# Two-layer trunk with a chunked recurrence, two attentions and gated feed-forward

A Trainium2 kernel in raw Bass, and a series of changes to it. Each change is traced through the code, then its result is given.

The kernel runs DEPTH = 2 layers in a hardware loop on each engine over a 1024-wide, 256-token activation kept in SBUF. The sync queue streams weight units into a ring of three slots in raw, GpSimd issues the DMAs for the modulation weights, and TensorE multiplies each unit into PSUM banks. ScalarE empties banks through Copy, Sigmoid and other functions, while VectorE does the norms, the token shift, the recurrence's elementwise steps, softmax scaling and the residual updates. The large buffer proj holds 28 tiles of 257 columns, column 0 standing for the token before the first, and its first eight tiles are reused as the recurrence buffer hP. Counting semaphores such as unit_done, feat_ok, gate_ok, mod_ok and rk_ev, with thresholds computed from the layer index, order hand-overs between engines.

## The inputs

The reference program's inputs, by name, type and shape:

~~~text
x: float32 [1, 256, 1024]
c: float32 [1, 1024]
positions: int32 [1, 256]
norm1_g: float32 [2, 1024]
norm2_g: float32 [2, 1024]
w_ada: float32 [2, 1024, 6144]
b_ada: float32 [2, 6144]
w_in: float32 [2, 1024, 6952]
mu_shift: float32 [2, 1792]
rw_w_up: float32 [2, 64, 512]
rw_w0: float32 [2, 512]
rw_a_up: float32 [2, 64, 512]
rw_a0: float32 [2, 512]
rw_g_up: float32 [2, 128, 512]
rw_k_k: float32 [2, 512]
rw_k_a: float32 [2, 512]
rw_r_k: float32 [2, 512]
rw_gn_w: float32 [2, 512]
rw_gn_b: float32 [2, 512]
rw_vres_down: float32 [1, 1024, 32]
rw_vres_mu: float32 [1, 32]
rw_vres_up: float32 [1, 32, 512]
rw_v0: float32 [1, 512]
fox_b_f: float32 [2, 8]
mla_q_norm_g: float32 [2, 256]
mla_w_q_up: float32 [2, 256, 768]
mla_kv_norm_g: float32 [2, 256]
mla_w_kv_up: float32 [2, 256, 1024]
w_branch: float32 [2, 3, 512, 1024]
w_o: float32 [2, 1024, 1024]
ffn_w_up: float32 [2, 1024, 5632]
ffn_conv_w: float32 [2, 3, 5632]
ffn_conv_b: float32 [2, 5632]
ffn_w_down: float32 [2, 2816, 1024]
final_g: float32 [1024]
~~~

## The kernel

This version passes the check below. Parts that the changes do not touch are left out, as marked.

~~~python
from contextlib import ExitStack
import concourse.bass as bass
from concourse import mybir
F32 = mybir.dt.float32
I32 = mybir.dt.int32
ALU = mybir.AluOpType
ACT = mybir.ActivationFunctionType
AX = mybir.AxisListType
P = 128
D_MODEL, SEQ, DEPTH = 1024, 256, 2
KT = D_MODEL // P
TB = SEQ // P
H, HD = 8, 64
NOPE, ROPE = 64, 32
D_FF = 2816
FT = D_FF // P
CHUNK = 64
NCH = SEQ // CHUNK
UNIT = 2048
RING = 3
T_R, T_K, T_V, T_WA, T_GL, T_MIX, T_MQ, T_MKV, T_FQ, T_FK = 0, 4, 8, 12, 13, 14, 15, 17, 19, 23
N_FEAT = 27
U_FEAT, U_FV, U_LORA, U_QUP, U_KVUP = 0, 14, 16, 17, 18
U_GATE, U_BR, U_WO, U_FF = 19, 31, 37, 41
N_UNITS = U_FF + 3 * (FT // 2)
SLOT_UNITS = [len(range(s, N_UNITS, RING)) for s in range(RING)]
C_N1, C_N2, C_BADA, C_MU, C_W0, C_A0, C_V0 = 0, 8, 16, 64, 78, 82, 86
C_KK, C_KA, C_RK, C_GW, C_GB, C_MIX, C_MQ, C_MKV, C_FLAG = 90, 94, 98, 102, 106, 110, 111, 113, 115
C_CW, C_CB = 120, 252
N_PAR = 296
LEVELS = [2, 4, 8, 16, 32]
K_ID, K_ONES, K_BLK = 0, 128, 384
K_MS, K_MI, K_ML, K_N2T, K_N2, K_OFF = 512, 640, 768, 896, 1024, 1152
K_CAUS, K_RST, K_TRIG, K_FG = 1792, 2048, 2304, 2308
N_CON = 2316
NEG = -1e30
RSQ_E = 0.6065306597126334
TWO_PI = 6.283185307179586
PI2_A, PI2_B = 6.28125, 0.0019350051879882812
PI2_C = TWO_PI - PI2_A - PI2_B
MAGIC = 12582912.0
ADA_UNITS = 16
LOW = ["ready", "ksq", "bonus"]
# ... lines 44 to 56 left out
RK = {n: i + 1 for i, n in enumerate(rk_names())}
N_MM = len(RK) - 1
N_EV = len(RK) + 1
def bass_trunk(nc, xT, cT, pos, par, con, wada, ws, out):
    ctx = ExitStack()
    with ctx:
        def sb(name, shape, dt=F32):
            return ctx.enter_context(nc.sbuf_tensor(name, shape, dt))
        sems = {}
        def sem(name):
            sems[name] = ctx.enter_context(nc.semaphore(name))
            return sems[name]
# ... lines 69 to 71 left out
        sq = sb("sq", [P, KT, SEQ])
        proj = sb("proj", [P, 28, SEQ + 1])
        vf = sb("vf", [P, TB, 512])
        y = sb("y", [P, 12, SEQ])
# ... lines 76 to 91 left out
        def wk(at, *shape):
            n = 1
            for s in shape:
                n *= s
            v = work[:, at:at + n]
            if len(shape) == 1:
                return v
            if len(shape) == 2:
                return v.rearrange("p (a b) -> p a b", a=shape[0])
            return v.rearrange("p (a b c) -> p a b c", a=shape[0], b=shape[1])
# ... lines 102 to 120 left out
        gT = y[0:64, 4:12, :].rearrange("p a t -> p (a t)").rearrange("p (q h c) -> p q h c", q=NCH, h=H)
        hP = proj[0:64, 0:8, :].rearrange("p a t -> p (a t)")[:, 0:NCH * H * HD].rearrange("p (q h c) -> p q h c", q=NCH, h=H)
        st = sb("st", [64, NCH - 1, H, HD])
        pc = sb("pc", [64, NCH, H])
# ... lines 125 to 148 left out
        ps = ctx.enter_context(nc.psum_tensor("ps", [P, 8, 512], F32))
        def unit_at(layer, u):
            return layer * N_UNITS + u + 1 + RING
        def mm_at(layer, name):
            return layer * N_MM + RK[name] - 1
        def ev_at(layer, name):
            return layer * N_EV + RK[name]
        def two(bank):
            return ps[:, bank, :].rearrange("p (a t) -> p a t", a=2)
        def four(bank):
            return ps[:, bank, :].rearrange("p (a t) -> p a t", a=4)
        def span(bank):
            return ps[:, bank:bank + 2, :].rearrange("p b (a t) -> p (b a) t", a=2)
        landed = [sem(f"landed{s}") for s in range(RING)]
        unit_done = sem("unit_done")
        loaded = sem("loaded")
        ada_in = [sem("ada_in0"), sem("ada_in1")]
        ada_used = sem("ada_used")
        mod_ps = sem("mod_ps")
        mod_ok = sem("mod_ok")
        trig_r = sem("trig_r")
        trig_ok = sem("trig_ok")
        csig_ok = sem("csig_ok")
        dv = sem("dv")
        passed = sem("passed")
        sq_ok = sem("sq_ok")
        ss_ps = sem("ss_ps")
        rec_ok = sem("rec_ok")
        rt_ok = sem("rt_ok")
        h_ok = sem("h_ok")
        feat_ok = sem("feat_ok")
        fv_ok = sem("fv_ok")
        shift_ok = sem("shift_ok")
        tanh_ok = sem("tanh_ok")
        rk_mm = sem("rk_mm")
        rk_ev = sem("rk_ev")
        lora_ok = sem("lora_ok")
        cum_ok = sem("cum_ok")
        exp_ok = sem("exp_ok")
        lat_ok = sem("lat_ok")
        up_ps = sem("up_ps")
        up_ok = sem("up_ok")
# ... lines 191 to 201 left out
        o_ok = sem("o_ok")
        gate_ok = sem("gate_ok")
        br_ok = sem("br_ok")
        x_ok = sem("x_ok")
        cv_ok = sem("cv_ok")
        cv2_ok = sem("cv2_ok")
        si_ok = sem("si_ok")
        act_ok = sem("act_ok")
        dn_ps = sem("dn_ps")
        fin_ok = sem("fin_ok")
        out_ok = sem("out_ok")
        N_FF = FT
        N_IT = FT // 2
        ident = cn[:, K_ID:K_ID + P]
        ones = cn[:, K_ONES:K_ONES + P]
        blk = cn[:, K_BLK:K_BLK + P]
        block = ctx.enter_context(nc.Block())
        def alone(eng):
            eng.sem_inc(passed, 1)
        @block.sync
        def _(sp):
            for dst, src in ((cn[:, :], con), (parall[:, :, :], par), (cc[:, :], cT), (x[:, :, :], xT),
                             (posi[:, :], pos)):
                sp.dma_start(dst, src).then_inc(loaded, 16)
            def load(layer, u):
                lag = {0: 2, 1: 2}.get(u, RING)
                sp.wait_ge(unit_done, layer * N_UNITS + u + RING - lag + 1)
                sp.dma_start(raw[:, u % RING, :], ws[bass.ds(layer * N_UNITS + u, 1), :, :].rearrange("a p n -> (a p) n")
                             ).then_inc(landed[u % RING], 16)
            with sp.Fori(0, DEPTH) as layer:
                n3 = (N_UNITS // RING) * RING
                for u in range(RING):
                    load(layer, u)
                with sp.Fori(1, N_UNITS // RING) as i:
                    for s in range(RING):
                        sp.wait_ge(unit_done, layer * N_UNITS + i * RING + s + 1)
                        sp.dma_start(raw[:, s, :], ws[bass.ds(layer * N_UNITS + i * RING + s, 1), :, :]
                                     .rearrange("a p n -> (a p) n")).then_inc(landed[s], 16)
                for u in range(n3, N_UNITS):
                    load(layer, u)
            sp.wait_ge(fin_ok, 1)
            sp.dma_start(out, h[:, :, :]).then_inc(out_ok, 16)
            sp.wait_ge(out_ok, 16)
        @block.gpsimd
        def _(pool):
            def third(t):
                for k in range(ADA_UNITS):
                    pool.wait_ge(ada_used, t * ADA_UNITS + k + 1)
                    alone(pool)
                    pool.dma_start(ada[:, k % 2, :], wada[bass.ds(t * (ADA_UNITS // 2) + k // 2, 1), :, k % 2 * 1024:(k % 2 + 1) * 1024]
                                   .rearrange("a p n -> (a p) n")).then_inc(ada_in[k % 2], 16)
            third(0)
            with pool.Fori(0, DEPTH) as layer:
                pool.wait_ge(fl_cum, layer + 1)
                alone(pool)
                pool.dma_start(fa[0:1, :, :].rearrange("p h t -> p (h t)"), fcum).then_inc(fl_dma, 16)
                pool.dma_start(fb[1:2, :, :].rearrange("p h t -> p (h t)"), fneg).then_inc(fl_dma, 16)
                for j in range(3):
                    third(layer * 3 + j + 1)
        @block.scalar
        def _(a):
            a.wait_ge(loaded, 16 * 5)
            a.activation(csig[:, :], cc[:, :], ACT.Sigmoid).then_inc(csig_ok, 1)
            a.wait_ge(trig_r, 1)
            a.activation(trig[:, :], trig[:, :], ACT.Sin).then_inc(trig_ok, 1)
            with a.Fori(0, DEPTH) as l:
                def norm(k, src, n):
                    a.wait_ge(rec_ok, l * 4 + k)
                    a.activation(rsl[:, 0, :], rt[:, :], ACT.Sqrt).then_inc(rt_ok, 1)
                norm(1, None, None)
                with a.Fori(0, 7) as i:
                    for j in range(2):
                        a.wait_ge(unit_done, unit_at(l, i * 2 + j))
                        a.activation(proj[:, bass.ds(i * 4 + 2 * j, 2), 1:SEQ + 1], two(j), ACT.Copy).then_inc(feat_ok, 1)
                for u in range(2):
                    a.wait_ge(unit_done, unit_at(l, U_FV + u))
                    a.activation(vf[:, :, u * 256:(u + 1) * 256], two(u), ACT.Copy).then_inc(fv_ok, 1)
                a.wait_ge(shift_ok, l + 1)
                a.activation(tw[0:64, :], proj[0:64, T_WA, 1:], ACT.Tanh).then_inc(tanh_ok, 1)
                a.activation(tw[64:128, :], proj[64:128, T_WA, 1:], ACT.Copy).then_inc(tanh_ok, 1)
                a.activation(wk(256, 256), proj[:, T_GL, 1:], ACT.Sigmoid).then_inc(tanh_ok, 1)
                a.wait_ge(unit_done, unit_at(l, U_LORA))
                for m in range(4):
# ... lines 285 to 319 left out
                for n in range(2 * H):
                    scale = HD ** -0.5 if n < H else (NOPE + ROPE) ** -0.5
                    a.wait_ge(s_ok, l * 2 * H + n + 1)
                    if n >= 2:
# ... lines 324 to 336 left out
                with a.Fori(0, 4) as i:
                    for j in range(3):
                        a.wait_ge(unit_done, unit_at(l, U_GATE + i * 3 + j))
                        a.activation(gates[:, bass.ds(i * 6 + 2 * j, 2), :], two(j), ACT.Sigmoid).then_inc(gate_ok, 1)
                norm(4, None, None)
                with a.Fori(0, N_IT) as i:
# ... lines 343 to 355 left out
        def _(v):
            count = [0]
            base = [0]
            def step(ins, layer=None):
                ins.then_inc(dv, 1)
                count[0] += 1
                v.wait_ge(dv, base[0] + count[0])
            def rms_scale(nth, src, n, dst_eps):
                v.wait_ge(ss_ps, nth)
                step(v.tensor_scalar(rs[:, :], ps[:, 0, 0:SEQ], 1.0 / n, dst_eps, ALU.mult, ALU.add))
                v.reciprocal(rt[:, :], rs[:, :]).then_inc(rec_ok, 1)
                v.wait_ge(rt_ok, nth)
            def ada_third(t, dst):
                for k in range(ADA_UNITS):
                    v.wait_ge(ada_in[k % 2], 16 * (t * (ADA_UNITS // 2) + k // 2 + 1))
                    half = acc[:, k % 2 * 1024:(k % 2 + 1) * 1024]
                    if k < 2:
                        if not (isinstance(t, int) and t == 0):
                            v.wait_ge(mod_ps, t)
                        v.tensor_scalar(half, ada[:, k % 2, :], cc[:, 0:1], None, ALU.mult).then_inc(ada_used, 1)
                    else:
                        v.wait_ge(ada_used, t * ADA_UNITS + k - 1 + 2)
                        v.scalar_tensor_tensor(half, ada[:, k % 2, :], cc[:, k // 2:k // 2 + 1], half,
                                               ALU.mult, ALU.add).then_inc(ada_used, 1)
            def mod_third(t, dst, bias):
                v.wait_ge(mod_ps, t + 1)
                v.tensor_tensor(dst, ps[:, 7, 0:16], bias, ALU.add).then_inc(mod_ok, 1)
                v.wait_ge(mod_ok, t + 1)
            v.sem_inc(unit_done, RING)
            v.sem_inc(ada_used, 2)
            v.sem_inc(act_ok, 2)
            v.sem_inc(feat_ok, 2)
            v.sem_inc(gate_ok, 3)
            v.memset(v1st[:, :, :], 0.0)
            v.memset(proj[:, :, 0:1], 0.0)
            v.wait_ge(loaded, 16 * 5)
            v.wait_ge(csig_ok, 1)
            step(v.tensor_tensor(cc[:, :], cc[:, :], csig[:, :], ALU.mult))
            step(v.tensor_copy(sq[:, 0, :], posi[:, :]))
            step(v.tensor_scalar(sq[:, 0, :], sq[:, 0, :], cn[:, K_TRIG:K_TRIG + 1], None, ALU.mult))
            step(v.tensor_scalar(sq[:, 1, :], sq[:, 0, :], 1.0 / TWO_PI, cn[:, K_TRIG + 1:K_TRIG + 2], ALU.mult, ALU.add))
            step(v.tensor_scalar(sq[:, 2, :], sq[:, 1, :], MAGIC, None, ALU.add))
            step(v.tensor_scalar(sq[:, 1, :], sq[:, 2, :], MAGIC, None, ALU.subtract))
            for c in (PI2_A, PI2_B, PI2_C):
                step(v.scalar_tensor_tensor(sq[:, 0, :], sq[:, 1, :], -c, sq[:, 0, :], ALU.mult, ALU.add))
            step(v.tensor_scalar(sq[:, 0, :], sq[:, 0, :], cn[:, K_TRIG + 2:K_TRIG + 3], None, ALU.add))
            v.tensor_scalar(trig[:, :], sq[:, 0, :], -3.1415925, 3.1415925, ALU.max, ALU.min).then_inc(trig_r, 1)
            v.wait_ge(trig_ok, 1)
            step(v.tensor_scalar(trig[:, :], trig[:, :], cn[:, K_TRIG + 3:K_TRIG + 4], None, ALU.mult))
            ada_third(0, None)
            mod_third(0, mod[:, 0:16], parall[:, 0, C_BADA:C_BADA + 16])
            pre = count[0]
            count[0] = 0
            with v.Fori(0, DEPTH) as l:
                base[0] = l * N_DV + pre
                step(v.tensor_copy(pr[:, :], parall[:, bass.ds(l, 1), :]))
                def norm(nth, g_col, sc_col, sh_col):
                    v.tensor_scalar(gain[:, :], mod[:, sc_col:sc_col + KT], 1.0, None, ALU.add)
                    v.tensor_tensor(sq[:, :, :], x[:, :, :], x[:, :, :], ALU.mult).then_inc(sq_ok, 1)
                    v.wait_ge(sq_ok, nth)
                    step(v.tensor_tensor(gain[:, :], gain[:, :], pr[:, g_col:g_col + KT], ALU.mult))
                    rms_scale(nth, None, D_MODEL, 1e-6)
                    step(v.tensor_tensor(sq[:, :, :], x[:, :, :],
                                         rsl[:, 0:1, :].broadcast_to([P, KT, SEQ]), ALU.mult))
                    for k in range(KT):
                        v.tensor_scalar(h[:, k, :], sq[:, k, :], gain[:, k:k + 1], mod[:, sh_col + k:sh_col + k + 1],
                                        ALU.mult, ALU.add).then_inc(h_ok, 1)
                norm(l * 4 + 1, C_N1, 8, 0)
                v.wait_ge(feat_ok, l * 14 + 16)
                for t0 in range(0, 15, 5):
                    v.tensor_tensor(sq[:, 0:5, :], proj[:, t0:t0 + 5, 0:SEQ], proj[:, t0:t0 + 5, 1:SEQ + 1],
                                    ALU.subtract).then_inc(dv, 1)
                    count[0] += 1
                    v.wait_ge(dv, base[0] + count[0])
                    for t in range(t0, t0 + 5):
                        r0, r1 = (32, 64) if t == T_MIX else (0, P)
                        mu = pr[r0:r1, C_MIX:C_MIX + 1] if t == T_MIX else pr[:, C_MU + t:C_MU + t + 1]
                        ins = v.scalar_tensor_tensor(proj[r0:r1, t, 1:SEQ + 1], sq[r0:r1, t - t0, :], mu,
                                                     proj[r0:r1, t, 1:SEQ + 1], ALU.mult, ALU.add)
                        if t == t0 + 4 and t != T_MIX:
                            step(ins)
                ins.then_inc(shift_ok, 1)
                v.wait_ge(shift_ok, l + 1)
                rr, kx, vx = (proj[:, t:t + 4, 1:SEQ + 1] for t in (T_R, T_K, T_V))
                v.wait_ge(lora_ok, l + 1)
                flag = pr[:, C_FLAG:C_FLAG + 1]
# ... lines 442 to 491 left out
                def evac(ins, wait=True):
                    ins.then_inc(rk_ev, 1)
                    ev[0] += 1
                    v.wait_ge(rk_ev, l * N_EV + ev[0])
                def mask(at, n=4):
                    return cn[:, at:at + P].rearrange("p (a t) -> p a t", a=1).broadcast_to([P, n, P])
                for b in range(TB):
# ... lines 499 to 504 left out
                    for par_ in range(2):
# ... lines 506 to 518 left out
                        for i in range(len(LEVELS)):
# ... lines 520 to 522 left out
                            v.wait_ge(rk_ev, l * N_EV + ev[0])
                            if not last:
                                v.tensor_tensor(tt, tt, four(7), ALU.subtract)
                                v.tensor_tensor(loT, lbT, mask(K_OFF + (i + 1) * P), ALU.mult)
# ... lines 527 to 536 left out
                            q = 2 * b + c
                            hh = ps[0:64, 3 + c, 0:256].rearrange("p (m c) -> p m c", m=4)
                            g4 = ps[0:64, 5 + c, 0:256].rearrange("p (m c) -> p m c", m=4)
                            v.tensor_tensor(hP[:, q, par_::2, :], hh,
                                            pc[:, q, par_::2].rearrange("p (m o) -> p m o", o=1).broadcast_to([64, 4, 64]), ALU.mult)
                            ins = v.tensor_tensor(gT[:, q, par_::2, :],
                                                  cn[0:64, K_ID:K_ID + 64].rearrange("p (a t) -> p a t", a=1).broadcast_to([64, 4, 64]),
                                                  g4, ALU.subtract)
                        evac(ins)
                v.tensor_scalar(st[:, 0, :, :], hP[:, 0, :, :], -1.0, None, ALU.mult).then_inc(rk_ev, 1)
                ev[0] += 1
                v.wait_ge(rk_ev, l * N_EV + ev[0])
                for q in range(1, NCH - 1):
                    v.wait_ge(rk_mm, mm_at(l, f"st{q}"))
                    step(v.tensor_tensor(stn[0:64], ps[0:64, 7, :].rearrange("p (h c) -> p h c", h=H),
                                         pc[:, q, :].rearrange("p (m o) -> p m o", o=1).broadcast_to([64, H, 64]), ALU.mult))
                    evac(v.tensor_tensor(st[:, q, :, :], stn[0:64], hP[:, q, :, :], ALU.subtract))
                v.memset(proj[0:64, 0:8, 0:1], 0.0)
                ya = y[:, 0:4, :]
                v.wait_ge(rk_mm, mm_at(l, "y"))
                v.tensor_tensor(ya[:, :, CHUNK:], ya[:, :, CHUNK:], span(0)[:, :, CHUNK:], ALU.add).then_inc(rk_ev, 1)
                ev[0] += 1
                v.wait_ge(rk_ev, l * N_EV + ev[0])
                v.wait_ge(rk_mm, mm_at(l, "mean"))
                step(v.scalar_tensor_tensor(ya, span(2), -1.0 / HD, ya, ALU.mult, ALU.add))
                evac(v.tensor_tensor(tmp, ya, ya, ALU.mult))
                v.wait_ge(rk_mm, mm_at(l, "var"))
                step(v.tensor_scalar(tmp, span(4), 1.0 / HD, 64e-5, ALU.mult, ALU.add))
                v.reciprocal(tmp, tmp).then_inc(rk_ev, 1)
                v.wait_ge(exp_ok, l * 3 + 3)
                step(v.tensor_tensor(ya, ya, tmp, ALU.mult))
                for m in range(4):
                    ins = v.tensor_scalar(y[:, m, :], y[:, m, :], pr[:, C_GW + m:C_GW + m + 1],
                                          pr[:, C_GB + m:C_GB + m + 1], ALU.mult, ALU.add)
                step(ins)
                step(v.tensor_tensor(ya, ya, bon, ALU.add))
                step(v.tensor_tensor(ya, ya, gg, ALU.mult))
                for k, (t0, c0) in enumerate(((T_MQ, C_MQ), (T_MKV, C_MKV))):
                    src = proj[:, t0:t0 + 2, 1:SEQ + 1]
                    v.tensor_tensor(sq[:, 0:2, :], src, src, ALU.mult).then_inc(sq_ok, 1)
                    rms_scale(l * 4 + 2 + k, None, 256, 1e-6)
# ... lines 578 to 581 left out
                    v.wait_ge(lat_ok, l * 2 + k + 1)
                step(v.tensor_scalar(flog, proj[0:8, T_MIX, 1:SEQ + 1], pr[0:8, C_MIX:C_MIX + 1], None, ALU.add))
                step(v.tensor_scalar(fneg, flog, -1.0, None, ALU.mult))
                v.tensor_tensor(ft, flog, fneg, ALU.min).then_inc(fl_in, 1)
# ... lines 586 to 594 left out
                sin = trig[96:128, :].rearrange("p (a t) -> p a t", a=1)
                step(v.tensor_tensor(rtmp[:, 0, :], proj[96:128, T_MIX, 1:SEQ + 1], trig[96:128, :], ALU.mult))
                step(v.tensor_tensor(rtmp[:, 1, :], proj[64:96, T_MIX, 1:SEQ + 1], trig[64:96, :], ALU.mult))
                step(v.tensor_tensor(rtmp[:, 0, :], rtmp[:, 0, :], rtmp[:, 1, :], ALU.add))
                step(v.tensor_copy(kh[64:96, :, :], rtmp[:, 0:1, :].broadcast_to([32, H, SEQ])))
                v.wait_ge(unit_done, unit_at(l, U_QUP))
                for i in range(4):
                    v.tensor_tensor(rtmp[:, 2 * i:2 * i + 2, :], two(i)[96:128], sin.broadcast_to([32, 2, SEQ]), ALU.mult) if i else step(
                        v.tensor_tensor(rtmp[:, 2 * i:2 * i + 2, :], two(i)[96:128], sin.broadcast_to([32, 2, SEQ]), ALU.mult))
                    step(v.tensor_tensor(qh[64:96, 2 * i:2 * i + 2, :], two(i)[64:96], cos.broadcast_to([32, 2, SEQ]), ALU.mult))
                v.tensor_tensor(qh[64:96, :, :], qh[64:96, :, :], rtmp[:, :, :], ALU.add).then_inc(up_ok, 1)
                for n in range(2 * H):
                    scale = HD ** -0.5 if n < H else (NOPE + ROPE) ** -0.5
                    v.wait_ge(s_ps, l * 2 * H + n + 1)
                    if n >= 2:
                        v.wait_ge(p_ok, l * 2 * H + n - 1)
                    alone(v)
                    v.tensor_tensor_reduce(sc[:, n % 2, 0:128], ps[:, n % 2, 0:128], cn[:, K_CAUS + 128:K_CAUS + 256],
                                           1.0, NEG, ALU.add, ALU.max, mx[:, n % 2, 0:1])
                    step(v.tensor_tensor_reduce(sc[:, n % 2, 128:384], ps[:, n % 2, 128:384], cn[:, K_CAUS:K_CAUS + 256],
                                                1.0, NEG, ALU.add, ALU.max, mx[:, n % 2, 1:2]))
                    v.tensor_scalar(nb[:, n % 2, :], mx[:, n % 2, :], -scale, None, ALU.mult).then_inc(s_ok, 1)
                    v.wait_ge(p_ok, l * 2 * H + n + 1)
                    step(v.reciprocal(rd[:, n % 2, :], den[:, n % 2, :]))
                    v.tensor_scalar(pp[:, n % 2, 0:128], pp[:, n % 2, 0:128], rd[:, n % 2, 0:1], None, ALU.mult)
                    v.tensor_scalar(pp[:, n % 2, 128:384], pp[:, n % 2, 128:384], rd[:, n % 2, 1:2], None,
                                    ALU.mult).then_inc(pn_ok, 1)
                for j in range(3):
                    ada_third(l * 3 + j + 1, None)
                    lo = (j + 1) % 3 * 16
                    bl = pr[:, C_BADA + lo:C_BADA + lo + 16] if j < 2 else parall[:, 1, C_BADA:C_BADA + 16]
                    mod_third(l * 3 + j + 1, mod[:, lo:lo + 16], bl)
                for g in range(3):
                    for i in range(4):
                        n = g * 4 + i
                        v.wait_ge(unit_done, unit_at(l, U_BR + n // 2))
                        v.wait_ge(gate_ok, l * 12 + 15)
                        gt = gates[:, g * 8 + 2 * i:g * 8 + 2 * i + 2, :]
                        mg = merged[:, 2 * i:2 * i + 2, :]
                        if g == 0:
                            v.tensor_tensor(mg, two(n % 4), gt, ALU.mult).then_inc(br_ok, 1)
                        else:
                            m2 = mt[:, n % 2, :].rearrange("p (a t) -> p a t", a=2)
                            step(v.tensor_tensor(m2, two(n % 4), gt, ALU.mult))
                            v.tensor_tensor(mg, mg, m2, ALU.add).then_inc(br_ok, 1)
                        v.wait_ge(br_ok, l * 12 + n + 1)
                for i in range(4):
                    v.wait_ge(unit_done, unit_at(l, U_WO + i))
                    for e in range(2):
                        k = 2 * i + e
                        v.scalar_tensor_tensor(x[:, k, :], two(4 + i)[:, e, :], mod[:, 16 + k:17 + k], x[:, k, :],
                                               ALU.mult, ALU.add).then_inc(x_ok, 1)
                v.wait_ge(x_ok, l * 16 + 8)
                norm(l * 4 + 4, C_N2, 32, 24)
                b_loop = base[0] + count[0]
                with v.Fori(0, N_IT) as i:
                    for j in range(2):
                        for e in range(2):
# ... lines 653 to 661 left out
                            if e == 0:
                                ins.then_inc(cv2_ok, 1)
                            else:
                                ins.then_inc(dv, 1)
                        v.wait_ge(dv, b_loop + (i * 2 + j) * 3 + 3)
# ... lines 667 to 677 left out
            assert count[0] == N_DV, count[0]
            base[0], count[0] = DEPTH * N_DV + pre, 0
            v.tensor_tensor(sq[:, :, :], x[:, :, :], x[:, :, :], ALU.mult).then_inc(sq_ok, 1)
            rms_scale(DEPTH * 4 + 1, None, D_MODEL, 1e-6)
            step(v.tensor_tensor(sq[:, :, :], x[:, :, :], rsl[:, 0:1, :].broadcast_to([P, KT, SEQ]), ALU.mult))
            for k in range(KT):
                ins = v.tensor_scalar(h[:, k, :], sq[:, k, :], cn[:, K_FG + k:K_FG + k + 1], None, ALU.mult)
            ins.then_inc(fin_ok, 1)
        @block.tensor
        def _(pe):
            def mm(o, lhsT, rhs_, start=True, stop=True):
                return pe.matmul(o, lhsT, rhs_, start=start, stop=stop)
            def arrived(l, u):
                s = u % RING
                pe.wait_ge(landed[s], (l * SLOT_UNITS[s] + u // RING + 1) * 16)
            def mod_sum(t):
                pe.wait_ge(ada_used, (t + 1) * ADA_UNITS + 2)
                if not (isinstance(t, int) and t == 0):
                    pe.wait_ge(mod_ok, t)
                for m in range(16):
                    last = mm(ps[:, 7, m:m + 1], acc[:, m * P:(m + 1) * P], ones[:, 0:1])
                last.then_inc(mod_ps, 1)
            def sumsq(nth, n):
                pe.wait_ge(sq_ok, nth)
                for k in range(n):
                    last = mm(ps[:, 0, 0:SEQ], ones, sq[:, k, :], k == 0, k == n - 1)
                last.then_inc(ss_ps, 1)
            def pair(s, bank, k_tiles=KT, src=None, n=2):
                for j in range(n):
                    for k in range(k_tiles):
                        last = mm(two(bank)[:, j, :], raw[:, s, (j * k_tiles + k) * P:(j * k_tiles + k + 1) * P],
                                  src[:, k, :], k == 0, k == k_tiles - 1)
                return last
            mod_sum(0)
            with pe.Fori(0, DEPTH) as l:
                def rk(name):
                    return ev_at(l, name)
                sumsq(l * 4 + 1, KT)
                pe.wait_ge(h_ok, l * 16 + KT)
                alone(pe)
                with pe.Fori(0, 2) as i:
                    for u in range(6):
                        s = u % RING
                        pe.wait_ge(landed[s], (l * SLOT_UNITS[s] + i * 2 + u // RING + 1) * 16)
                        pe.wait_ge(feat_ok, l * 14 + i * 6 + u + 1)
                        pair(s, u % 2, src=h).then_inc(unit_done, 1)
                for u in range(12, 14):
                    arrived(l, u)
                    pe.wait_ge(feat_ok, l * 14 + u + 1)
                    pair(u % RING, u % 2, src=h).then_inc(unit_done, 1)
                for u in range(2):
                    arrived(l, U_FV + u)
                    pe.wait_ge(feat_ok, l * 14 + 15 + u)
                    for b in range(TB):
                        for k in range(KT):
                            last = mm(two(u)[:, b, :], h[:, k, b * P:(b + 1) * P],
                                      raw[:, (U_FV + u) % RING, k * 256:(k + 1) * 256], k == 0, k == KT - 1)
                    last.then_inc(unit_done, 1)
                arrived(l, U_LORA)
                pe.wait_ge(tanh_ok, l * 3 + 3)
                pe.wait_ge(fv_ok, l * 2 + 2)
                s = U_LORA % RING
                for m in range(4):
                    mm(span(0)[:, m, :], raw[0:64, s, m * P:(m + 1) * P], tw[0:64, :])
                    mm(span(2)[:, m, :], raw[64:128, s, m * P:(m + 1) * P], tw[64:128, :])
                    mm(span(4)[:, m, :], raw[:, s, 512 + m * P:512 + (m + 1) * P], wk(256, 256))
                    last = mm(span(6)[:, m, :], raw[32:64, s, 1024 + m * P:1024 + (m + 1) * P], proj[32:64, T_MIX, 1:SEQ + 1])
                last.then_inc(unit_done, 1)
                pe.wait_ge(rk_ev, rk("ready"))
                for e in range(2):
# ... lines 748 to 752 left out
                for b in range(TB):
                    pe.wait_ge(rk_ev, rk(f"tr{b}") - 1)
                    t0 = b * P
                    for m in range(4):
                        for i, srcv in enumerate((ar[:, m, b, 0, :], bet[:, m, t0:t0 + P], kap[:, m, t0:t0 + P],
                                                  proj[:, T_V + m, 1 + t0:1 + t0 + P])):
                            last = pe.transpose(ps[:, i, m * P:(m + 1) * P], srcv, ident)
                    last.then_inc(rk_mm, 1)
                    for par_ in range(2):
                        g = f"{b}{par_}"
                        p0 = 64 * par_
                        pe.wait_ge(rk_ev, rk(f"S{g}") - 1)
                        alone(pe)
                        for m in range(4):
                            arb = ar[p0:p0 + 64, m, b, :, :].rearrange("p e t -> p (e t)")
# ... lines 768 to 805 left out
                for q in range(1, NCH - 1):
                    pe.wait_ge(rk_ev, rk(f"st{q}"))
                    alone(pe)
                    for hd in range(H):
                        last = mm(ps[0:64, 7, hd * 64:(hd + 1) * 64], gT[:, q, hd, :], st[:, q - 1, hd, :])
                    last.then_inc(rk_mm, 1)
                pe.wait_ge(rk_ev, rk("y"))
                alone(pe)
                for hd in range(H):
                    m, p0 = hd // 2, 64 * (hd % 2)
# ... lines 816 to 852 left out
                def scores(n):
                    if n >= 2:
                        pe.wait_ge(s_ok, l * 2 * H + n - 1)
                    for b in range(TB):
                        o = ps[:, n % 2, 128 * b:128 + 256 * b]
                        nk = P * (b + 1)
                        if n < H:
                            p0 = 64 * (n % 2)
                            mm(o, proj[p0:p0 + 64, T_FQ + n // 2, 1 + b * P:1 + (b + 1) * P],
                               proj[p0:p0 + 64, T_FK + n // 2, 1:1 + nk], True, False)
                            last = mm(o, fa[:, n, b * P:(b + 1) * P], fb[:, n, 0:nk], False, True)
                        else:
                            last = mm(o, qh[:, n - H, b * P:(b + 1) * P], kh[:, n - H, 0:nk])
                    last.then_inc(s_ps, 1)
                def products(n):
# ... lines 868 to 874 left out
                    if n >= 4:
                        pe.wait_ge(o_ok, l * H + n // 2 - 1)
                    vv = vf if n < H else vm
                    hd = n % H
                    o = ps[64 * (n % 2):64 * (n % 2) + 64, 4 + n // 2 % 2, 0:SEQ]
                    mm(o[:, 0:P], vv[:, 0, hd * 64:(hd + 1) * 64], pT[:, n % 2, 0:P])
                    mm(o[:, P:SEQ], vv[:, 0, hd * 64:(hd + 1) * 64], pT[:, n % 2, P:2 * P], True, False)
                    mm(o[:, P:SEQ], vv[:, 1, hd * 64:(hd + 1) * 64], pT[:, n % 2, 2 * P:3 * P], False, True).then_inc(o_ps, 1)
                scores(0)
                for n in range(2 * H):
                    if n + 1 < 2 * H:
                        scores(n + 1)
                    products(n)
                pe.wait_ge(s_ok, l * 2 * H + 2 * H)
                alone(pe)
                with pe.Fori(0, 4) as i:
                    for j in range(3):
                        u = U_GATE + j
                        s = u % RING
                        pe.wait_ge(landed[s], (l * SLOT_UNITS[s] + i + u // RING + 1) * 16)
                        pe.wait_ge(gate_ok, l * 12 + i * 3 + j + 1)
                        pair(s, j, src=h).then_inc(unit_done, 1)
                for j in range(3):
                    mod_sum(l * 3 + j + 1)
                pe.wait_ge(gate_ok, l * 12 + 15)
                for i in range(6):
                    u = U_BR + i
                    arrived(l, u)
                    for e in range(2):
                        n = 2 * i + e
                        if n >= 4:
                            pe.wait_ge(br_ok, l * 12 + n - 3)
                        for j in range(2):
                            for k in range(4):
                                last = mm(two(n % 4)[:, j, :], raw[:, u % RING, ((2 * e + j) * 4 + k) * P:((2 * e + j) * 4 + k + 1) * P],
                                          y[:, (i // 2) * 4 + k, :], k == 0, k == 3)
                    last.then_inc(unit_done, 1)
                pe.wait_ge(br_ok, l * 12 + 12)
                for i in range(4):
                    arrived(l, U_WO + i)
                    pair((U_WO + i) % RING, 4 + i, src=merged).then_inc(unit_done, 1)
                sumsq(l * 4 + 4, KT)
# ... lines 917 to 940 left out
N_DV = 171
# ... lines 942 to 965 left out
def _tiles(w):
    k, n = w.shape
    return w.reshape(k // P, P, n // P, P).transpose(1, 2, 0, 3)
def kernel(**inputs):
# ... lines 970 to 1051 left out
    args = [nc.dram_tensor(k, a.shape, mybir.dt.from_np(a.dtype), kind="ExternalInput").ap() for k, a in arrays.items()]
    args.append(nc.dram_tensor("out", (P, KT, SEQ), F32, kind="ExternalOutput").ap())
# ... lines 1054 to 1057 left out
~~~

## The check

Each version is built for the chip and then run in the instruction-level simulator with its race detector on. The run must end, and the outputs must be finite and agree with the reference within bounds. A version can fail by a data race (a PSUM bank conflict among them), a semaphore race, a deadlock, NaN or inf, wrong values, a read of memory that it has not written, or a refusal by the build. The simulator fills memory that was never written with NaN and refuses most reads of bytes that still belong to an earlier tile.

## Change 1, to the kernel above

~~~diff
--- before.py
+++ after.py
@@ -628,7 +628,7 @@
                     for i in range(4):
                         n = g * 4 + i
                         v.wait_ge(unit_done, unit_at(l, U_BR + n // 2))
-                        v.wait_ge(gate_ok, l * 12 + 15)
+                        v.wait_ge(gate_ok, l * 12 + 12)
                         gt = gates[:, g * 8 + 2 * i:g * 8 + 2 * i + 2, :]
                         mg = merged[:, 2 * i:2 * i + 2, :]
                         if g == 0:
~~~

The change lowers VectorE's wait on gate_ok in the branch-merge loop from l * 12 + 15 to l * 12 + 12, leaving v.sem_inc(gate_ok, 3) and TensorE's wait untouched. Two things are to be checked: whether every ScalarE write of gates is ordered before VectorE's read of gt, and whether the unit_done wait at U_BR is reached only after TensorE's own gate_ok wait.

ScalarE fills gates with `a.activation(gates[:, bass.ds(i * 6 + 2 * j, 2), :], two(j), ACT.Sigmoid).then_inc(gate_ok, 1)`, four trips of three, so 12 increments a layer on top of `v.sem_inc(gate_ok, 3)`. A count of l * 12 + 15 stands for all twelve writes. The new count, l * 12 + 12, stands for nine, which cover slices 0 to 17. The group g = 2 reads slices 16 to 23, so this wait alone leaves slices 18 to 23 unordered.

The line above it is `v.wait_ge(unit_done, unit_at(l, U_BR + n // 2))`. For n = 0 the threshold is l * 74 + 31 + 1 + 3. The counter starts at 3 and TensorE adds one per unit, so the wait needs unit 31 of this layer finished. TensorE issues unit 31 only behind its own `pe.wait_ge(gate_ok, l * 12 + 15)`, which needs all twelve sigmoids.

The chain is therefore sigmoids, gate_ok, unit 31, unit_done, then VectorE's read of gt. Every slice is written before it is read.

Verdict: it passes the check.

Result: the version passed the check.

## Change 2, to the kernel above

~~~diff
--- before.py
+++ after.py
@@ -551,7 +551,6 @@
                     step(v.tensor_tensor(stn[0:64], ps[0:64, 7, :].rearrange("p (h c) -> p h c", h=H),
                                          pc[:, q, :].rearrange("p (m o) -> p m o", o=1).broadcast_to([64, H, 64]), ALU.mult))
                     evac(v.tensor_tensor(st[:, q, :, :], stn[0:64], hP[:, q, :, :], ALU.subtract))
-                v.memset(proj[0:64, 0:8, 0:1], 0.0)
                 ya = y[:, 0:4, :]
                 v.wait_ge(rk_mm, mm_at(l, "y"))
                 v.tensor_tensor(ya[:, :, CHUNK:], ya[:, :, CHUNK:], span(0)[:, :, CHUNK:], ALU.add).then_inc(rk_ev, 1)
~~~

The change deletes the VectorE memset that writes zero to proj[0:64, 0:8, 0:1] after the last st step of each layer. Two things are to be checked: whether the hP view of proj leaves column 0 of tiles 0 to 7 unwritten, and whether that column holds zero whenever the token-shift subtraction reads proj[:, t0:t0 + 5, 0:SEQ].

Each tile of proj has SEQ + 1 = 257 columns. The view hP flattens `proj[0:64, 0:8, :]` to 8 * 257 = 2056 elements and keeps the first NCH * H * HD = 4 * 8 * 64 = 2048. Column 0 of tile a lies at flat index 257 * a: 0, 257, and so on up to 1799. All eight lie inside the view. Index 0 is q = 0, head 0, and index 257 is q = 0, head 4, and VectorE writes both through `v.tensor_tensor(hP[:, q, par_::2, :], hh,` in every layer.

The initial `v.memset(proj[:, :, 0:1], 0.0)` runs once, ahead of the layer loop, so layer 0 shifts against zero. ScalarE's feature copies write only columns `1:SEQ + 1`, so in layer 1 nothing printed puts zero back in column 0.

In layer 1 the subtraction then reads `proj[:, t0:t0 + 5, 0:SEQ]` with layer 0's recurrence products in column 0, partitions 0 to 63, of tiles 0 to 7, the T_R and T_K tiles. Token 0 is mixed with those numbers instead of zero, and the recurrence carries the error to later tokens.

Verdict: it gives wrong values.

Result: the version gave wrong values.

~~~text
output 0 (1, 256, 1024): relative error 1.113e-01 (under 2e-2 is asked for); farthest at (0, 2, 629): 67.73456573486328 for -78.97756958007812
~~~

## Change 3, on top of change 1

~~~diff
--- before.py
+++ after.py
@@ -370,8 +370,7 @@
                     v.wait_ge(ada_in[k % 2], 16 * (t * (ADA_UNITS // 2) + k // 2 + 1))
                     half = acc[:, k % 2 * 1024:(k % 2 + 1) * 1024]
                     if k < 2:
-                        if not (isinstance(t, int) and t == 0):
-                            v.wait_ge(mod_ps, t)
+                        v.wait_ge(mod_ps, t)
                         v.tensor_scalar(half, ada[:, k % 2, :], cc[:, 0:1], None, ALU.mult).then_inc(ada_used, 1)
                     else:
                         v.wait_ge(ada_used, t * ADA_UNITS + k - 1 + 2)
@@ -421,7 +420,7 @@
                         v.tensor_scalar(h[:, k, :], sq[:, k, :], gain[:, k:k + 1], mod[:, sh_col + k:sh_col + k + 1],
                                         ALU.mult, ALU.add).then_inc(h_ok, 1)
                 norm(l * 4 + 1, C_N1, 8, 0)
-                v.wait_ge(feat_ok, l * 14 + 16)
+                v.wait_ge(feat_ok, l * 14 + 14)
                 for t0 in range(0, 15, 5):
                     v.tensor_tensor(sq[:, 0:5, :], proj[:, t0:t0 + 5, 0:SEQ], proj[:, t0:t0 + 5, 1:SEQ + 1],
                                     ALU.subtract).then_inc(dv, 1)
@@ -692,8 +691,7 @@
                 pe.wait_ge(landed[s], (l * SLOT_UNITS[s] + u // RING + 1) * 16)
             def mod_sum(t):
                 pe.wait_ge(ada_used, (t + 1) * ADA_UNITS + 2)
-                if not (isinstance(t, int) and t == 0):
-                    pe.wait_ge(mod_ok, t)
+                pe.wait_ge(mod_ok, t)
                 for m in range(16):
                     last = mm(ps[:, 7, m:m + 1], acc[:, m * P:(m + 1) * P], ones[:, 0:1])
                 last.then_inc(mod_ps, 1)
@@ -719,15 +717,18 @@
                     for u in range(6):
                         s = u % RING
                         pe.wait_ge(landed[s], (l * SLOT_UNITS[s] + i * 2 + u // RING + 1) * 16)
-                        pe.wait_ge(feat_ok, l * 14 + i * 6 + u + 1)
+                        if u >= 2:
+                            pe.wait_ge(feat_ok, l * 14 + i * 6 + u - 1)
+                        else:
+                            pe.wait_ge(feat_ok, l * 14 + i * 6)
                         pair(s, u % 2, src=h).then_inc(unit_done, 1)
                 for u in range(12, 14):
                     arrived(l, u)
-                    pe.wait_ge(feat_ok, l * 14 + u + 1)
+                    pe.wait_ge(feat_ok, l * 14 + u - 1)
                     pair(u % RING, u % 2, src=h).then_inc(unit_done, 1)
                 for u in range(2):
                     arrived(l, U_FV + u)
-                    pe.wait_ge(feat_ok, l * 14 + 15 + u)
+                    pe.wait_ge(feat_ok, l * 14 + 13 + u)
                     for b in range(TB):
                         for k in range(KT):
                             last = mm(two(u)[:, b, :], h[:, k, b * P:(b + 1) * P],
@@ -892,11 +893,12 @@
                         u = U_GATE + j
                         s = u % RING
                         pe.wait_ge(landed[s], (l * SLOT_UNITS[s] + i + u // RING + 1) * 16)
-                        pe.wait_ge(gate_ok, l * 12 + i * 3 + j + 1)
+                        if j == 0:
+                            pe.wait_ge(gate_ok, l * 12 + i * 3)
                         pair(s, j, src=h).then_inc(unit_done, 1)
                 for j in range(3):
                     mod_sum(l * 3 + j + 1)
-                pe.wait_ge(gate_ok, l * 12 + 15)
+                pe.wait_ge(gate_ok, l * 12 + 12)
                 for i in range(6):
                     u = U_BR + i
                     arrived(l, u)
~~~

The change makes the mod_ps and mod_ok waits unconditional, lowers feat_ok and gate_ok thresholds on VectorE and TensorE, and keeps only the first gate wait of each three. Two things are to be checked: whether each feat_ok wait, counting v.sem_inc(feat_ok, 2), implies ScalarE has emptied the bank pair rewrites, and whether the gate_ok waits, counting v.sem_inc(gate_ok, 3), imply the same.

Feature unit k writes bank k % 2, which ScalarE's copy of unit k - 2 read last. `v.sem_inc(feat_ok, 2)` is still there, so after k - 1 copies of layer l the counter stands at l * 14 + k + 1. The new line `pe.wait_ge(feat_ok, l * 14 + i * 6 + u - 1)` asks for two fewer.

In layer 0, trip 0, unit 2 asks for feat_ok >= 1, and the initial 2 meets that before any copy. TensorE finishes unit 0 in bank 0, which releases ScalarE's copy of `two(0)`, then does unit 1 in bank 1 and starts unit 2 in bank 0. Its other wait, on landed[2], concerns only the weight DMA. ScalarE's read of bank 0 and TensorE's write to it are unordered over all 128 partitions. The Trainium skill's PSUM page says that two engines on one bank and quadrant at once collide, without arbitration.

gate_ok has the same fault: with the initial 3, trip i = 1 asks for 3 and needs no sigmoid, though banks 0 to 2 may still hold trip 0. The feature loop comes earlier in layer 0, so its conflict is met first.

Verdict: it fails with a data race.

Result: the version failed with a data race.

~~~text
PsumBankConflict: PSUM bank conflict (core 0): PE WRITE(ps) and the earlier Activation READ(ps) both use PSUM bank 0, partitions 0-31, and nothing orders them: the earlier instruction is Activation instruction #4 and engine PE is only synchronized with Activation instructions through #3. Two engines may not access one 2048-byte PSUM bank within the same 32-partition quadrant at the same time, reads included and whether or not their bytes overlap (here partitions 0-127 on Activation and 0-127 on PE): the bank is one single-ported RAM per partition and the hardware does not arbitrate. On trn2 the NEFF runs to completion and NRT reports TRAINIUM_NC_ERROR_TYPE_PSUM_COLLISION (NRT_EXEC_COMPLETED_WITH_ERR, code 1004), a colliding read can return corrupted data and a colliding Activation or DVE write is mostly dropped; measured for every pairing of a PE write, an Activation read or write and a DVE read or write in one block, clean across quadrants and across banks. Order the two with a semaphore wait, or put them on different banks. (neuron-cc's scheduler fences such pairs, in a pass concourse does not run; Tile serializes the accesses to each PSUM bank.)
[cut]
~~~

## Change 4, on top of change 1

~~~diff
--- before.py
+++ after.py
@@ -170,7 +170,6 @@
         trig_ok = sem("trig_ok")
         csig_ok = sem("csig_ok")
         dv = sem("dv")
-        passed = sem("passed")
         sq_ok = sem("sq_ok")
         ss_ps = sem("ss_ps")
         rec_ok = sem("rec_ok")
@@ -217,7 +216,7 @@
         blk = cn[:, K_BLK:K_BLK + P]
         block = ctx.enter_context(nc.Block())
         def alone(eng):
-            eng.sem_inc(passed, 1)
+            eng.wait_ge(loaded, 16 * 5)
         @block.sync
         def _(sp):
             for dst, src in ((cn[:, :], con), (parall[:, :, :], par), (cc[:, :], cT), (x[:, :, :], xT),
@@ -370,8 +369,7 @@
                     v.wait_ge(ada_in[k % 2], 16 * (t * (ADA_UNITS // 2) + k // 2 + 1))
                     half = acc[:, k % 2 * 1024:(k % 2 + 1) * 1024]
                     if k < 2:
-                        if not (isinstance(t, int) and t == 0):
-                            v.wait_ge(mod_ps, t)
+                        v.wait_ge(mod_ps, t)
                         v.tensor_scalar(half, ada[:, k % 2, :], cc[:, 0:1], None, ALU.mult).then_inc(ada_used, 1)
                     else:
                         v.wait_ge(ada_used, t * ADA_UNITS + k - 1 + 2)
@@ -384,8 +382,6 @@
             v.sem_inc(unit_done, RING)
             v.sem_inc(ada_used, 2)
             v.sem_inc(act_ok, 2)
-            v.sem_inc(feat_ok, 2)
-            v.sem_inc(gate_ok, 3)
             v.memset(v1st[:, :, :], 0.0)
             v.memset(proj[:, :, 0:1], 0.0)
             v.wait_ge(loaded, 16 * 5)
@@ -421,7 +417,7 @@
                         v.tensor_scalar(h[:, k, :], sq[:, k, :], gain[:, k:k + 1], mod[:, sh_col + k:sh_col + k + 1],
                                         ALU.mult, ALU.add).then_inc(h_ok, 1)
                 norm(l * 4 + 1, C_N1, 8, 0)
-                v.wait_ge(feat_ok, l * 14 + 16)
+                v.wait_ge(feat_ok, l * 14 + 14)
                 for t0 in range(0, 15, 5):
                     v.tensor_tensor(sq[:, 0:5, :], proj[:, t0:t0 + 5, 0:SEQ], proj[:, t0:t0 + 5, 1:SEQ + 1],
                                     ALU.subtract).then_inc(dv, 1)
@@ -692,8 +688,7 @@
                 pe.wait_ge(landed[s], (l * SLOT_UNITS[s] + u // RING + 1) * 16)
             def mod_sum(t):
                 pe.wait_ge(ada_used, (t + 1) * ADA_UNITS + 2)
-                if not (isinstance(t, int) and t == 0):
-                    pe.wait_ge(mod_ok, t)
+                pe.wait_ge(mod_ok, t)
                 for m in range(16):
                     last = mm(ps[:, 7, m:m + 1], acc[:, m * P:(m + 1) * P], ones[:, 0:1])
                 last.then_inc(mod_ps, 1)
@@ -719,15 +714,18 @@
                     for u in range(6):
                         s = u % RING
                         pe.wait_ge(landed[s], (l * SLOT_UNITS[s] + i * 2 + u // RING + 1) * 16)
-                        pe.wait_ge(feat_ok, l * 14 + i * 6 + u + 1)
+                        if u >= 2:
+                            pe.wait_ge(feat_ok, l * 14 + i * 6 + u - 1)
+                        else:
+                            pe.wait_ge(feat_ok, l * 14 + i * 6)
                         pair(s, u % 2, src=h).then_inc(unit_done, 1)
                 for u in range(12, 14):
                     arrived(l, u)
-                    pe.wait_ge(feat_ok, l * 14 + u + 1)
+                    pe.wait_ge(feat_ok, l * 14 + u - 1)
                     pair(u % RING, u % 2, src=h).then_inc(unit_done, 1)
                 for u in range(2):
                     arrived(l, U_FV + u)
-                    pe.wait_ge(feat_ok, l * 14 + 15 + u)
+                    pe.wait_ge(feat_ok, l * 14 + 13 + u)
                     for b in range(TB):
                         for k in range(KT):
                             last = mm(two(u)[:, b, :], h[:, k, b * P:(b + 1) * P],
@@ -892,11 +890,12 @@
                         u = U_GATE + j
                         s = u % RING
                         pe.wait_ge(landed[s], (l * SLOT_UNITS[s] + i + u // RING + 1) * 16)
-                        pe.wait_ge(gate_ok, l * 12 + i * 3 + j + 1)
+                        if j == 0:
+                            pe.wait_ge(gate_ok, l * 12 + i * 3)
                         pair(s, j, src=h).then_inc(unit_done, 1)
                 for j in range(3):
                     mod_sum(l * 3 + j + 1)
-                pe.wait_ge(gate_ok, l * 12 + 15)
+                pe.wait_ge(gate_ok, l * 12 + 12)
                 for i in range(6):
                     u = U_BR + i
                     arrived(l, u)
~~~

The change drops the initial increments of feat_ok and gate_ok, lowers their thresholds, makes the mod_ps and mod_ok waits unconditional, and turns alone into a wait on loaded. Two things are to be checked: whether every feat_ok and gate_ok wait still implies ScalarE has emptied the bank being rewritten, and whether alone's wait on loaded can always be met and preserves the wait before it.

With the initial increments gone, feat_ok equals the number of ScalarE copies. Unit k rewrites the bank read by copy k - 2, so it needs l * 14 + k - 1. For u >= 2 the wait is exactly `l * 14 + i * 6 + u - 1`. For u of 0 and 1, `l * 14 + i * 6` asks for every copy of the trips before, whose matmuls are already issued. Units 12 and 13 ask for 11 and 12 copies, the U_FV units for 13 and 14, and VectorE for all 14.

At j == 0, `l * 12 + i * 3` means that all sigmoids of the trips before are done, so banks 0 to 2 are empty. `l * 12 + 12` means all twelve. At t = 0 the mod_ps and mod_ok waits compare with 0 and hold at once.

The sync queue issues five DMAs onto loaded with no wait ahead of them, 16 each, and no printed line lowers that count, so 80 is always reached. In alone the new wait follows, for example, `pe.wait_ge(h_ok, l * 16 + KT)` in one instruction stream. It only adds a condition, and the wait before it still blocks.

Verdict: it passes the check.

Result: the version passed the check.

## Change 5, on top of change 4

~~~diff
--- before.py
+++ after.py
@@ -170,6 +170,7 @@
         trig_ok = sem("trig_ok")
         csig_ok = sem("csig_ok")
         dv = sem("dv")
+        passed = sem("passed")
         sq_ok = sem("sq_ok")
         ss_ps = sem("ss_ps")
         rec_ok = sem("rec_ok")
@@ -216,7 +217,7 @@
         blk = cn[:, K_BLK:K_BLK + P]
         block = ctx.enter_context(nc.Block())
         def alone(eng):
-            eng.wait_ge(loaded, 16 * 5)
+            eng.sem_inc(passed, 1)
         @block.sync
         def _(sp):
             for dst, src in ((cn[:, :], con), (parall[:, :, :], par), (cc[:, :], cT), (x[:, :, :], xT),
~~~

The change declares the semaphore passed again and makes alone increment it instead of waiting on loaded. Two things are to be checked: whether increments of passed from several engines, with no wait on it, are free of a semaphore race, and whether every read of DMA-loaded buffers such as cn on TensorE stays ordered after loaded without the wait in alone.

The printed calls of alone are on GpSimd, VectorE and TensorE, and each now runs `eng.sem_inc(passed, 1)`. Every such instruction adds one, so the final count is the same in any interleaving. No printed line waits on passed, so no instruction's start depends on which engine's increment lands first. The waits ahead of the calls, such as `pe.wait_ge(h_ok, l * 16 + KT)`, remain in their queues.

TensorE's first read of a DMA-loaded buffer is `ones`, a slice of cn, in mod_sum(0). That call stands behind `pe.wait_ge(ada_used, (t + 1) * ADA_UNITS + 2)`, a threshold of 18. VectorE gives 2 by `v.sem_inc(ada_used, 2)`, and the other 16 come only from the operations of ada_third(0), which it issues after `v.wait_ge(loaded, 16 * 5)`. TensorE's later uses of ident, ones and blk follow that wait in its program.

ScalarE opens with its own wait on `loaded`, and GpSimd's printed DMAs touch none of the five loaded buffers. Every such read stays ordered without the wait in alone.

Verdict: it passes the check.

Result: the version passed the check.

## Change 6, to the kernel above

~~~diff
--- before.py
+++ after.py
@@ -421,7 +421,7 @@
                         v.tensor_scalar(h[:, k, :], sq[:, k, :], gain[:, k:k + 1], mod[:, sh_col + k:sh_col + k + 1],
                                         ALU.mult, ALU.add).then_inc(h_ok, 1)
                 norm(l * 4 + 1, C_N1, 8, 0)
-                v.wait_ge(feat_ok, l * 14 + 16)
+                v.wait_ge(feat_ok, l * 14 + 14)
                 for t0 in range(0, 15, 5):
                     v.tensor_tensor(sq[:, 0:5, :], proj[:, t0:t0 + 5, 0:SEQ], proj[:, t0:t0 + 5, 1:SEQ + 1],
                                     ALU.subtract).then_inc(dv, 1)
~~~

The change lowers VectorE's feat_ok wait before the token shift from l * 14 + 16 to l * 14 + 14, leaving v.sem_inc(feat_ok, 2) in place. Two things are to be checked: whether that count guarantees ScalarE has written all proj tiles the shift reads, and whether later reads of the remaining proj tiles are ordered after their ScalarE copies by other waits.

ScalarE's feature copy number 2 * i + j writes proj tiles 4 * i + 2 * j and the next one, so copy k covers tiles 2k and 2k + 1. Each adds one to feat_ok, which starts at 2. The threshold l * 14 + 14 is therefore reached with 12 copies of layer l, numbers 0 to 11, which cover tiles 0 to 23. The token shift loops over t0 = 0, 5, 10 and reads and rewrites tiles 0 to 14, which need copies 0 to 7 only. All are complete.

Copies 12 and 13 write tiles 24 to 27. VectorE's printed reads after the shift stay within the 12 copies: T_MIX is tile 14, T_MQ is 15 and 16, and T_MKV is 17 and 18. The T_FK tiles, 23 to 26, are read by TensorE in scores. Before that TensorE passes `pe.wait_ge(feat_ok, l * 14 + 15 + u)`, which at u = 1 is l * 14 + 16, the initial 2 plus all 14 copies.

Each reader thus has its own sufficient count, and none relied on the two counts taken off this wait.

Verdict: it passes the check.

Result: the version passed the check.
